# A change to a kernel

A Trainium2 kernel in raw Bass. Each change is traced through the code before it is run; then its result is given, and at the end why.

## The inputs

From the reference program:

~~~python
D_MODEL = 1024
BATCH = 1
SEQ = 256
DEPTH = 2
HEAD_DIM = 64
D_FF = 2816
MACARON_WEIGHT = 0.5
NORM_EPS = 1e-6
QBLK = 128
GATHER_QBLK = 16
NEG_INF = -1e30
FORCE_SCORE = 1e9
REL_BUCKETS = 32
REL_MAX_DIST = 1024
A_SLOT = 0
C_SLOT = 8
D_SLOT = 16
REL_SLOTS = 24
A_HEADS = 8
A_KV_HEADS = 2
A_WINDOW = 128
B_HEADS = 8
MLA_Q_RANK = 256
MLA_KV_RANK = 128
MLA_NOPE = 64
MLA_ROPE = 32
MLA_V = 64
ROPE_THETA = 10000.0
C_HEADS = 8
C_KV_HEADS = 2
CMP_BLOCK = 32
CMP_STRIDE = 16
CMP_HIDDEN = 256
SEL_BLOCK = 64
SEL_TOPK = 8
NSA_WINDOW = 256
D_HEADS = 8
MOBA_BLOCK = 256
MOBA_TOPK = 3
AB_COLS = (A_HEADS * HEAD_DIM, A_KV_HEADS * HEAD_DIM, A_KV_HEADS * HEAD_DIM, MLA_Q_RANK, MLA_KV_RANK, MLA_ROPE)
CD_COLS = (C_HEADS * HEAD_DIM,) + (C_KV_HEADS * HEAD_DIM,) * 6 + (3 * C_HEADS,) + (D_HEADS * HEAD_DIM,) * 3
AB_OUT = A_HEADS * HEAD_DIM + B_HEADS * MLA_V
CD_OUT = C_HEADS * HEAD_DIM + D_HEADS * HEAD_DIM
kernel_name = 'hybrid_swa_mla_nsa_moba_macaron'
def setup_inputs(seed: int = 0) -> dict:
    key = jax.random.key(seed)
    keys = iter(jax.random.split(key, 64))
    def normal(shape, scale):
        return scale * jax.random.normal(next(keys), shape, jnp.float32)
    def dense(fan_in, fan_out):
        return normal((fan_in, fan_out), fan_in ** -0.5)
    def gain(n):
        return 1.0 + normal((n,), 0.05)
    def add_ffn(d, prefix):
        d[prefix + '_pre'] = gain(D_MODEL)
        d[prefix + '_post'] = gain(D_MODEL)
        d[prefix + '_wg'] = dense(D_MODEL, D_FF)
        d[prefix + '_wu'] = dense(D_MODEL, D_FF)
        d[prefix + '_wd'] = dense(D_FF, D_MODEL)
    d = {}
    d['x'] = normal((BATCH, SEQ, D_MODEL), 1.0)
    d['rel_bias_table'] = normal((REL_BUCKETS, REL_SLOTS), 0.3)
    add_ffn(d, 'l0_ffn1')
    d['l0_mix_pre'] = gain(D_MODEL)
    d['l0_mix_post'] = gain(D_MODEL)
    d['l0_w_in'] = dense(D_MODEL, sum(AB_COLS))
    d['l0_sinks'] = normal((A_HEADS,), 0.5)
    d['l0_mla_q_norm'] = gain(MLA_Q_RANK)
    d['l0_mla_w_uq'] = dense(MLA_Q_RANK, B_HEADS * (MLA_NOPE + MLA_ROPE))
    d['l0_mla_kv_norm'] = gain(MLA_KV_RANK)
    d['l0_mla_w_ukv'] = dense(MLA_KV_RANK, B_HEADS * (MLA_NOPE + MLA_V))
    d['l0_w_out'] = dense(AB_OUT, D_MODEL)
    add_ffn(d, 'l0_ffn2')
    add_ffn(d, 'l1_ffn1')
    d['l1_mix_pre'] = gain(D_MODEL)
    d['l1_mix_post'] = gain(D_MODEL)
    d['l1_w_in'] = dense(D_MODEL, sum(CD_COLS))
    d['l1_nsa_pe_k'] = normal((CMP_BLOCK, HEAD_DIM), 0.3)
    d['l1_nsa_pe_v'] = normal((CMP_BLOCK, HEAD_DIM), 0.3)
    d['l1_nsa_wk1'] = dense(CMP_BLOCK * HEAD_DIM, CMP_HIDDEN)
    d['l1_nsa_wk2'] = dense(CMP_HIDDEN, HEAD_DIM)
    d['l1_nsa_wv1'] = dense(CMP_BLOCK * HEAD_DIM, CMP_HIDDEN)
    d['l1_nsa_wv2'] = dense(CMP_HIDDEN, HEAD_DIM)
    d['l1_w_out'] = dense(CD_OUT, D_MODEL)
    add_ffn(d, 'l1_ffn2')
    return d
def setup_inputs(seed=0):
    import zlib
    import numpy as np
    out = dict(_drawn_inputs(seed))
    spreads = {}
    factors = {'l0_sinks': 7.022,
     'l0_ffn2_post': 3.419,
     'l1_ffn1_post': 3.712,
     'l1_nsa_pe_k': 5.097,
     'l1_ffn2_pre': 2.966,
     'l1_ffn2_post': 4.397,
     'l1_mix_post': 3.24}
    for name, (base, spread) in spreads.items():
        noise = np.random.default_rng([zlib.crc32(name.encode()), seed]).standard_normal(out[name].shape)
        drawn = base * np.exp(spread * noise) if base else spread * noise
        out[name] = jnp.asarray(drawn.astype(out[name].dtype))
    for name, factor in factors.items():
        out[name] = (out[name] * factor).astype(out[name].dtype)
    return out
~~~

## The kernel

This version passes the check below. Parts that the changes do not touch are left out, as marked.

~~~python
import math
from contextlib import ExitStack
import numpy as np
import concourse.bass as bass
from concourse import mybir
F32 = mybir.dt.float32
F32R = mybir.dt.float32r
ALU = mybir.AluOpType
ACT = mybir.ActivationFunctionType
AX = mybir.AxisListType.X
P = 128
SEQ = 256
TILES = SEQ // P
D = 1024
# ... lines 15 to 18 left out
HEAD = 64
HEADS = 8
BUCKETS, SLOTS, MAX_DIST = 32, 24, 1024
MLA_Q, MLA_KV, NOPE, ROPE = 256, 128, 64, 32
MLA_K = NOPE + ROPE
CMP_BLOCK, CMP_STRIDE, CMP_HID = 32, 16, 256
NCMP = (SEQ - CMP_BLOCK) // CMP_STRIDE + 1
CPAD = 16
# ... lines 27 to 29 left out
FC = FB // P
PEEL = 3
MAIN = KD * 512
DOWN = FC * D
# ... lines 34 to 47 left out
def trunk(nc, a, out):
# ... lines 49 to 67 left out
    job_base, n = {}, 0
    for name, k in job_counts:
        job_base[name] = n
# ... lines 71 to 87 left out
    ATT = {"swa": 0, "mla": 1, "slc": 2, "win": 3, "moba": 4}
    UNITS = TILES * HEADS
# ... lines 90 to 92 left out
    with ExitStack() as ctx:
        def sb(name, shape, dt=F32):
            return ctx.enter_context(nc.sbuf_tensor(name, shape, dt))
        def sem(name):
            return ctx.enter_context(nc.semaphore(name))
        ps = ctx.enter_context(nc.psum_tensor("ps", [P, 8, 512], F32))
# ... lines 99 to 104 stand in the diff
            pass
        down_lo = sb("down_lo", [P, DOWN], F32R)
        x = sb("x", [P, TILES, D])
        xn = sb("xn", [P, TILES, D])
        xt_hi = sb("xt_hi", [P, KD, SEQ], F32R)
        xt_lo = sb("xt_lo", [P, KD, SEQ], F32R)
        gpost = sb("gpost", [P, D])
        h = sb("h", [P, TILES, FB])
        with nc.sbuf_tensor("moba_k", [P, 4, SEQ], F32) as moba_k:
# ... lines 114 to 117 left out
        with nc.sbuf_tensor("end_hi", [P, DOWN], F32R) as end_hi, nc.sbuf_tensor("end_lo", [P, DOWN], F32R) as end_lo, \
                nc.sbuf_tensor("end_ht", [P, 2, FC, SEQ], F32R) as end_ht:
            pass
        heads = sb("heads", [P, 2 * DOWN])
        logit = sb("logit", [P, 3, SEQ])
# ... lines 123 to 136 left out
        low = sb("low", [P, len(ATT) * UNITS])
# ... lines 138 to 143 left out
        sink_exp = sb("sink_exp", [P, UNITS])
        gate = sb("gate", [P, TILES, 3 * HEADS])
        rope_cs = sb("rope_cs", [P, TILES, ROPE])
        w2k = sb("w2k", [P, 2, 2, HEAD])
        w2v = sb("w2v", [P, 2, HEAD])
        hid = sb("hid", [P, 2, 2 * NCMP])
# ... lines 150 to 157 stand in the diff
        end_ht_hi, end_ht_lo = end_ht[:, 0, :, :], end_ht[:, 1, :, :]
        grows0 = probt[0:8, 0, 0:P]
        stage = xn
        bias_rows = logit[0:SLOTS, :, :].rearrange("p t c -> p (t c)")[:, 0:ROW]
        attn = raw_down[:, :].rearrange("p (t c) -> p t c", t=TILES)
        latent = val2[:, :, :, :].rearrange("p t a c -> p t (a c)")[:, :, 0:MLA_KV + ROPE]
        mla_qt = bias[:, HEADS:2 * HEADS, :]
        mla_kt = qk
# ... lines 166 to 172 stand in the diff
        zk = logit[:, :, :].rearrange("p a b -> p (a b)")[:, 0:480].rearrange("p (m g c) -> p m g c", m=16, g=2)
        zv = probt[:, :, :].rearrange("p a b -> p (a b)")[:, 0:480].rearrange("p (m g c) -> p m g c", m=16, g=2)
        vcmp = h[:, :, :].rearrange("p g (a d) -> p g a d", a=4)
        branch = h[:, :, :].rearrange("p t c -> p (t c)").rearrange("p (h d) -> p h d", h=HEADS)
        def bias_of_slot(slot, keys):
            first = bias[:, slot, keys - 1:keys]
            return bass.AP(tensor=first.tensor, offset=first.offset, ap=[list(first.ap[0]), [-1, keys]])
        def score_bank(u):
            return ps[:, u % 3, :]
# ... lines 182 to 187 left out
        x_landed = [[sem(f"x_landed{t}_{part}") for part in range(2)] for t in range(TILES)]
        first_landed = [[sem(f"first_landed{n}_{i}") for i in range(m)] for n, m in enumerate(FIRST_PIECES)]
# ... lines 190 to 204 left out
        t_ready, t_hi, t_done = sem("t_ready"), sem("t_hi"), sem("t_done")
# ... lines 206 to 213 left out
        scores_ready, logits_ready, probs_ready = sem("scores_ready"), sem("logits_ready"), sem("probs_ready")
# ... lines 215 to 219 left out
        hid_ready, hid_done, hid_turned = sem("hid_ready"), sem("hid_done"), sem("hid_turned")
        hid_summed, hid_low = sem("hid_summed"), sem("hid_low")
# ... lines 222 to 227 stand in the diff
        stored = sem("stored")
        block = ctx.enter_context(nc.Block())
        scale_a = -HEAD ** -0.5
# ... lines 231 to 258 left out
        def pieces(n):
# ... lines 260 to 268 left out
            def part(half_no):
                lo, hi = half_no * MAIN // 2, (half_no + 1) * MAIN // 2
# ... lines 271 to 277 left out
        def cmp_view(t):
            return hid_rows[:, t, :, :, 0:CPAD].rearrange("p g a c -> p (g a) c")
# ... lines 280 to 291 left out
        MLA_TURNS = [(0, 0), (1, 0), (0, 2), (1, 2), (0, 4), (1, 4), (0, 6), (1, 6)]
        MLA_BANKS = (6, 1, 7, 0, 6, 7, 6, 7)
        def mla_bank(j):
            return ps[0:MLA_K, MLA_BANKS[j], :].rearrange("p (k t) -> p k t", k=2)
        t_banks = []
        for job in range(sum(k for _, k in job_counts)):
# ... lines 298 to 303 stand in the diff
            for part in range(2):
                cols = slice(part * 512, part * 512 + 512)
                queue.dma_start(x[:, t, cols], a["x"][0, t * P:(t + 1) * P, cols]).then_inc(x_landed[t][part], 16)
        def load_bias(queue, first, count, landed):
            src = bass.AP(tensor=rows_dram.tensor, offset=first * ROW, ap=[[1, P], [ROW, count], [1, SEQ]])
            queue.dma_start(bias[:, 0:count, :], src).then_inc(landed, 16)
        @block.sync
        def _(sp):
            def ffn_main(w, j, n):
# ... lines 313 to 316 left out
                for k in range(0, KD, size):
                    for i, part in enumerate(("wg", "wu")):
                        src = a[f"{w}_{part}"].rearrange("(k p) n -> p k n", p=P)[:, k:k + size, cols]
                        landed = first_landed[n][k // size] if early else main_landed[n % 2]
                        sp.dma_start(dst[:, k:k + size, i, :], src).then_inc(landed, 16)
            def ffn_down(w, j):
                rows = a[f"{w}_wd"].rearrange("(j c p) n -> j p c n", p=P, c=FC)
                src = rows[j] if isinstance(j, int) else rows[bass.ds(j, 1)].rearrange("o p c n -> (o p) c n")
                sp.dma_start(raw_down[:, :].rearrange("p (c n) -> p c n", c=FC), src).then_inc(down_landed, 16)
# ... lines 326 to 393 left out
        def _(pool):
# ... lines 395 to 415 left out
            for dst, src in loads:
                pool.dma_start(dst, src).then_inc(small_landed, 16)
# ... lines 418 to 437 left out
            def rope():
# ... lines 439 to 454 left out
                pool.wait_ge(logits_ready, UNITS)
                for t in range(TILES):
                    rope_op(pool.tensor_copy(mla_k[:, t, :, NOPE:MLA_K],
                                             k_rope[:, t, :].unsqueeze(1).to_broadcast([P, HEADS, ROPE])))
            zeroed = [0]
            def zero_q(buf):
                for i in range(2):
# ... lines 462 to 473 stand in the diff
                    pool.wait_ge(main_hi, 2 * n + 1 + i)
                    pool.tensor_tensor(part(w_lo), part(raw), part(w_hi).bitcast(F32), ALU.subtract).then_inc(main_lo, 1)
# ... lines 476 to 481 left out
            def add_branch(count, heads_out):
                for t in range(TILES):
                    pool.wait_ge(head_out, heads_out + t + 1)
                    dst = attn[:, t, 0:512].rearrange("p (h d) -> p h d", h=HEADS)
                    pool.tensor_tensor(dst, dst, branch, ALU.add).then_inc(branch_added, 1)
                    pool.wait_ge(branch_added, count + t + 1)
            lat = rstd_base["lat"]
            for r in range(n_rstd):
# ... lines 490 to 502 left out
                    split_both(n + 1)
# ... lines 504 to 513 stand in the diff
                size = D if not lat <= r < lat + 4 else (MLA_Q if r < lat + 2 else MLA_KV)
                c = ss_of[r]
                if ss_of.get(r + 1, n_ss) == c + 2:
                    pool.wait_ge(ss_ready, c + 2)
                    pool.tensor_scalar(meansq[:, r:r + 1], sumsq[:, c:c + 1], sumsq[:, c + 1:c + 2], D * EPS, ALU.add,
                                       ALU.add).then_inc(ms_ready, 1)
# ... lines 520 to 526 left out
        def _(act):
# ... lines 528 to 540 left out
            def split_main(n, g=lambda c, k: c, which=(0, 1)):
                act.wait_ge(main_landed[n % 2], g(landed_value(n), 32))
                wait_block_used(act, n - 2, g)
                for i in which:
                    part = pieces(n)[i]
                    act.activation(part(w_hi), part(raw), ACT.Copy).then_inc(main_hi, 1)
            def split_late(n):
                act.wait_ge(main_landed[n % 2], landed_value(n))
                wait_block_used(act, n - 2)
                for i in range(2):
                    part = first_piece(n % 2, i)
                    act.activation(part(w_hi), part(raw), ACT.Copy).then_inc((first_hi, main_hi)[i], 1)
                part = pieces(n)[1]
                act.activation(part(w_hi), part(raw), ACT.Copy).then_inc(main_hi, 1)
            def split_first(n, i):
                act.wait_ge(first_landed[n][i], 32)
                part = first_piece(n, i)
                act.activation(part(w_hi), part(raw), ACT.Copy).then_inc((first_hi, main_hi)[i % 2], 1)
            def turned_hi(name, t, gain=None, groups=range(len(XT_GROUPS))):
                base = TURNS[name]
                for i in groups:
                    group = XT_GROUPS[i]
                    act.wait_ge(xt_ready, 8 * base + 4 * t + i + 1)
                    for k in group:
                        kw = {} if gain is None else {"scale": gcol[:, gain + k:gain + k + 1]}
# ... lines 566 to 673 left out
            def project_out(j0, s_no, copies, tiles=range(TILES)):
                for t in tiles:
                    r = rstd_base[f"pre{s_no}"] + t
                    act.wait_ge(rstd_ready, r + 1)
                    act.wait_ge(proj_ready, j0 + t + 1)
                    for dst, src in copies(t):
                        act.activation(dst, src, ACT.Copy, scale=rstd[:, r:r + 1]).then_inc(proj_out, 1)
# ... lines 681 to 714 left out
            for k in range(3):
                job = job_base["lat"] + k
# ... lines 717 to 724 left out
            job = job_base["qa"] + 1
            by_pair = qk[:, HEADS // 2:HEADS, :].rearrange("p (k par) c -> p par k c", par=2)
            act.wait_ge(q_zeroed, 2)
            act.wait_ge(t_ready, job + 1)
# ... lines 729 to 731 left out
            ins.then_inc(t_done, 1)
            act.wait_ge(rstd_ready, lat + 4)
            for b in range(2):
                act.wait_ge(up_ready, 3 + b)
                act.activation(mla_q[:, 1, 4 * b:4 * b + 4, :], ps[:, 4 + b, 0:384].rearrange("p (h c) -> p h c", h=4),
                               ACT.Copy, scale=rstd[:, lat + 1:lat + 2]).then_inc(proj_out, 1)
            exps("swa")
            split_main(n0 + 4)
            def latent_kv(t, b, values):
                scale = rstd[:, lat + 2 + t:lat + 3 + t]
                kv = ps[:, 2 + 2 * t + b, :].rearrange("p (h c) -> p h c", h=4)
                if values:
                    act.activation(val[:, t, 256 * b:256 * b + 256].rearrange("p (h c) -> p h c", h=4),
                                   kv[:, :, NOPE:2 * NOPE], ACT.Copy, scale=scale).then_inc(proj_out, 1)
# ... lines 746 to 748 left out
            def turned_mla(j):
                _, hh = MLA_TURNS[j]
                act.wait_ge(mla_turned, j + 1)
                act.activation(mla_kt[0:MLA_K, hh:hh + 2, :], mla_bank(j), ACT.Copy).then_inc(mla_k_done, 1)
# ... lines 753 to 760 left out
            exps("mla", aside={0: lambda: turned_mla(5), 2: lambda: turned_mla(7)})
            turned_hi("out0", 0)
            act.wait_ge(pv_ready, 2 * UNITS)
# ... lines 764 to 770 left out
            j0 = proj_base["w_in1"]
            split_main(n0 + 1, which=(1,))
            project_out(j0, 4, lambda t: [(stage[:, t, 512:896], ps[:, 4 + t, 0:384]),
                                          (val2[:, t, 0, :], ps[:, 4 + t, 384:512])])
            split_main(n0 + 2)
            project_out(j0 + 2, 4, lambda t: [(stage[:, t, 0:512], ps[:, 2 + t, :])], tiles=(0,))
# ... lines 777 to 790 stand in the diff
            silu_hidden(0)
# ... lines 792 to 797 stand in the diff
            silu_hidden(1)
            act.wait_ge(t_ready, job_base["kw"] + 1)
            project_out(j0 + 8, 4, lambda t: [(stage[:, t, 512:1024], ps[:, 4 + t, :])], tiles=(0,))
            for t in range(TILES):
# ... lines 802 to 808 stand in the diff
            project_out(j0 + 10, 4, lambda t: [(val[:, t, :], ps[:, 2 + t, :])], tiles=(0,))
            for i in range(2):
                job = job_base["kd"] + i
                act.wait_ge(t_ready, job + 1)
                act.wait_ge(t_done, job)
                act.activation(moba_k[:, 2 * i:2 * i + 2, :], t_bank_two(job), ACT.Copy).then_inc(t_done, 1)
            project_out(j0 + 10, 4, lambda t: [(val[:, t, :], ps[:, 2 + t, :])], tiles=(1,))
            exps("slc", "win", "moba")
            turned_hi("out1", 0)
            act.wait_ge(pv_ready, UNITS * len(ATT))
# ... lines 819 to 823 left out
        def _(pe):
            def mm(dst, lhs, rhs, start, stop):
                return pe.matmul(dst, lhs, rhs, start=start, stop=stop, skip_group_check=True)
# ... lines 827 to 830 left out
            def turn(job, parts):
                in_bank = [j for j in range(job) if t_banks[j] == t_banks[job]]
                if in_bank:
                    pe.wait_ge(t_done, in_bank[-1] + 1)
                for dst, src in parts:
                    ins = pe.transpose(dst, src, ident[0:src.shape[0], 0:src.shape[0]])
                ins.then_inc(t_ready, 1)
# ... lines 838 to 887 left out
            def ffn(u, s_no, aside=None):
# ... lines 889 to 910 left out
                def rows_product(jc, t, part, operands):
                    hi, lo, w_down_hi, w_down_lo = operands
# ... lines 913 to 975 left out
            def attention(*parts, turned=None, aside={}):
                base = UNITS * ATT[parts[0][0]]
                count = UNITS * len(parts)
                def scores(u):
# ... lines 980 to 982 left out
                    if u == UNITS * ATT["mla"] + 1:
                        pe.wait_ge(proj_out, OUT["up"][0] + 3)
                    _, q_of, k_of, _ = parts[(u - base) // UNITS]
                    t, hh = u % UNITS // HEADS, u % HEADS
                    if u >= 3:
# ... lines 988 to 995 stand in the diff
                    if u in (1, 2):
                        pe.wait_ge(proj_out, OUT["up"][0] - 2 + u)
                    if u == UNITS * ATT["mla"]:
                        pe.wait_ge(proj_out, OUT["up"][1])
                    if u == UNITS * ATT["slc"]:
# ... lines 1001 to 1007 left out
                def values(u):
                    name, _, _, v_of = parts[(u - base) // UNITS]
                    t, hh = u % UNITS // HEADS, u % HEADS
                    pe.wait_ge(pt_copied, u + 1)
                    if u == UNITS * ATT["slc"]:
                        pe.wait_ge(t_done, job_base["kd"] + 2)
# ... lines 1014 to 1071 left out
            pe.wait_ge(t_done, job_base["lat"] + 3)
            pe.wait_ge(main_lo, 2 * n + 1)
            for t in range(TILES):
                for b in range(2):
                    if t == 0 and b == 1:
                        turn_queries()
                    for k in range(2):
                        cols = slice(k * 768 + b * 384, k * 768 + b * 384 + 384)
                        ins = three(ps[:, 2 + 2 * t + b, 0:384], lat_hi[:, k, t * P:(t + 1) * P],
                                    lat_lo[:, k, t * P:(t + 1) * P], w_hi[:, n % 2, cols], w_lo[:, n % 2, cols],
# ... lines 1082 to 1088 stand in the diff
            pe.wait_ge(main_lo, 2 * n + 2)
            for b in range(2):
                for t in range(TILES):
                    cols = slice(1536 + b * 512, 1536 + b * 512 + 512)
                    three(ps[:, 2 + 2 * t + b, :], lat_hi[:, 2, t * P:(t + 1) * P], lat_lo[:, 2, t * P:(t + 1) * P],
                          w_hi[:, n % 2, cols], w_lo[:, n % 2, cols], True, True).then_inc(up_ready, 1)
            pe.wait_ge(head_out, OUT_BEFORE["mla"])
            pe.wait_ge(rope_step, ROPE_Q)
            def turn_mla(j):
                i, hh = MLA_TURNS[j]
                src = (mla_q, mla_k)[i]
# ... lines 1100 to 1105 left out
                for k in range(2):
                    for t in range(TILES):
                        ins = pe.transpose(mla_bank(j)[:, k, t * P:(t + 1) * P], src[:, t, hh + k, :], ident[:, :])
                ins.then_inc(mla_turned, 1)
            turn_mla(0)
            pe.wait_ge(rope_step, ROPE_ALL)
            pe.wait_ge(proj_out, OUT["up"][0] + 2)
# ... lines 1113 to 1119 stand in the diff
            ffn(2, 3)
            n0 = first_block["l1_mix"]
            j0 = proj_base["w_in1"]
            project(n0, j0 + 0, 512, 4, s_no=4)
# ... lines 1124 to 1154 left out
            project(n0 + 4, j0 + 6, 512, 2, between=turn_window_keys_and_hidden)
            pe.wait_ge(t_done, job_base["kw"] + 1)
            hidden(1, n0 + 5, 6)
            pe.wait_ge(hid_spread, 1)
            for c in range(2):
# ... lines 1160 to 1171 stand in the diff
            pe.wait_ge(hid_spread, 5)
            for g in range(2):
                for c in range(2):
                    ins = mm(ps[:, 6, g * HEAD:(g + 1) * HEAD], hid_cols[:, c, g, :, :].rearrange("p a c -> p (a c)"),
                             w2v[:, c, :], c == 0, c == 1)
            ins.then_inc(cmp_kv_ready, 1)
            def turn_compressed_probs_and_q():
                for t in range(TILES):
                    pe.wait_ge(cmp_p_ready, t + 1)
                    for g in range(2):
# ... lines 1182 to 1188 stand in the diff
                turn_four("kd", 512)
            def compressed_values(t):
                pe.wait_ge(t_done, job_base["kd"] + 2)
                pe.wait_ge(cmp_t_done, t + 1)
                for g in range(2):
                    ins = mm(ps[:, 6 + t, g * 256:(g + 1) * 256], probt[:, t, g * P:(g + 1) * P],
                             vcmp[:, g, :, :].rearrange("p a d -> p (a d)"), True, True)
                ins.then_inc(cmp_o_ready, 1)
            pe.wait_ge(proj_out, OUT["w_in1"][3])
# ... lines 1198 to 1208 stand in the diff
            ffn(3, 5)
        @block.vector
        def _(dve):
            outs = [0]
            shares = [0]
            def split_main(n, hi=None, which=(0, 1)):
                for i in which:
                    part = pieces(n)[i]
                    dve.wait_ge(main_hi, (2 * n + 1 if hi is None else hi) + i)
                    dve.tensor_tensor(part(w_lo), part(raw), part(w_hi).bitcast(F32), ALU.subtract).then_inc(main_lo, 1)
# ... lines 1219 to 1230 left out
            def turned_lo(name, t, gain=None, chunks=range(KD)):
                for k in chunks:
# ... lines 1233 to 1235 left out
                    hi = xt_hi[:, k, t * P:(t + 1) * P].bitcast(F32)
                    lo = xt_lo[:, k, t * P:(t + 1) * P]
# ... lines 1238 to 1243 left out
            def turned_plain(name, count, dst, scale=1.0):
                for k in range(count):
                    job = job_base[name] + k
                    dve.wait_ge(t_ready, job + 1)
                    dve.tensor_scalar(dst(k), t_bank(job), scale, None, ALU.mult).then_inc(t_done, 1)
            def turned_q(name, half_of, slots_of, jobs=range(2)):
                for i in jobs:
                    job = job_base[name] + i
                    dve.wait_ge(t_ready, job + 1)
                    for par in range(2):
                        rows = slice(64 * half_of(i, par), 64 * half_of(i, par) + 64)
                        ins = dve.tensor_scalar(slots_of(i, par)[rows, :, :], t_bank_two(job)[64 * par:64 * par + 64, :, :],
                                                scale_a, None, ALU.mult)
                    ins.then_inc(t_done, 1)
# ... lines 1258 to 1370 left out
            def attention(*parts, turned=None, aside={}):
                base = UNITS * ATT[parts[0][0]]
                count = UNITS * len(parts)
                def logits(u):
                    name, bias_of, _ = parts[(u - base) // UNITS]
                    t, hh = u % UNITS // HEADS, u % HEADS
                    keys = P * (t + 1)
                    dve.wait_ge(scores_ready, u + 1)
                    if u >= 6:
                        dve.wait_ge(pt_ready, u - 5)
                    first = neg_sinks[:, hh:hh + 1] if name == "swa" else 3.0e38
                    dve.tensor_tensor_reduce(prob_slot(u)[:, 0:keys], score_bank(u)[:, 0:keys],
                                             bias_of(hh, keys), 1.0, first, ALU.add, ALU.min,
                                             low[:, u:u + 1]).then_inc(logits_ready, 1)
                    if name == "swa" and hh == HEADS - 1:
                        dve.wait_ge(logits_ready, u + 1)
                        cols = slice(u + 1 - HEADS, u + 1)
                        dve.tensor_tensor(sink_exp[:, cols], low[:, cols], sinks[:, :], ALU.add).then_inc(sink_added, 1)
                def copy(u):
                    keys = P * (u % UNITS // HEADS + 1)
                    dve.wait_ge(pt_ready, u + 1)
                    if u >= 4:
                        dve.wait_ge(pv_ready, u - 3)
                    dve.tensor_copy(probt_slot(u)[:, 0:keys], turned_bank(u)[:, 0:keys]).then_inc(pt_copied, 1)
                for n in range(count + LAG_V + 1):
                    if n < count:
                        logits(base + n)
                    if n in aside:
                        aside[n]()
                    if LAG_T <= n < count + LAG_T:
                        copy(base + n - LAG_T)
                        summed = n - LAG_T + 1
                        if summed % HEADS == 0:
                            parts[(summed - 1) // UNITS][2][0]((summed // HEADS - 1) % TILES)
                    if turned and n == count + LAG_T:
                        turned_lo(turned, 0)
                    done = n - LAG_V
                    if done > 0 and done % HEADS == 0:
                        dve.wait_ge(pv_ready, base + done)
                        parts[(done - 1) // UNITS][2][1]((done // HEADS - 1) % TILES)
# ... lines 1411 to 1467 left out
            for k in range(3):
                job = job_base["lat"] + k
# ... lines 1470 to 1478 left out
            for b in range(2):
                dve.wait_ge(up_ready, 1 + b)
                dve.tensor_scalar(mla_q[:, 0, 4 * b:4 * b + 4, :], ps[:, 2 + b, 0:384].rearrange("p (h c) -> p h c", h=4),
                                  rstd[:, lat:lat + 1], None, ALU.mult).then_inc(up_q_out, 1)
# ... lines 1483 to 1486 left out
            def latent_kv(t, values):
                dve.wait_ge(up_ready, 7 + t)
                kv = ps[:, 3 + 2 * t, :].rearrange("p (h c) -> p h c", h=4)
                if values:
                    dst, src = val[:, t, 256:512].rearrange("p (h c) -> p h c", h=4), kv[:, :, NOPE:2 * NOPE]
                else:
                    dst, src = mla_k[:, t, 4:8, 0:NOPE], kv[:, :, 0:NOPE]
                dve.tensor_scalar(dst, src, rstd[:, lat + 2 + t:lat + 3 + t], None, ALU.mult).then_inc(kv_out, 1)
            def turned_mla(j):
                _, hh = MLA_TURNS[j]
# ... lines 1497 to 1517 left out
            def add_places(i, z):
                job = job_base[("kvk", "kvv")[i]]
                dve.wait_ge(t_ready, job + 1)
                pe_cols = gcol[:, (G_PEK, G_PEV)[i]:(G_PEK, G_PEV)[i] + 16]
                for par in range(2):
                    for g in range(2):
                        rows = slice(64 * par, 64 * par + 64)
                        src = t_bank(job)[64 * g:64 * g + 64, :]
                        src = bass.AP(tensor=src.tensor, offset=src.offset + par,
# ... lines 1527 to 1544 stand in the diff
            z_low(1, zv)
            def sum_hidden(i, bank):
                dve.wait_ge(hid_ready, i + 1)
                dve.tensor_copy(logit[0:2 * NCMP, 2, :], ps[32:32 + 2 * NCMP, bank, 0:CMP_HID]).then_inc(hid_low, 1)
                dve.wait_ge(hid_low, i + 1)
                dve.tensor_tensor(logit[0:2 * NCMP, i, :], ps[0:2 * NCMP, bank, 0:CMP_HID], logit[0:2 * NCMP, 2, :],
# ... lines 1551 to 1571 stand in the diff
            dve.wait_ge(vcmp_zero, 2)
            for c in range(2):
                for g in range(2):
                    at = (2 * c + g) * NCMP
                    dve.tensor_copy(hid_cols[:, c, g, :, 0:NCMP],
                                    ps[:, 7, at:at + NCMP].unsqueeze(1).to_broadcast([P, 4, NCMP])).then_inc(hid_spread, 1)
            dve.wait_ge(const_step, N_CONST)
# ... lines 1579 to 1589 stand in the diff
            dve.tensor_scalar(gate[:, :, :], gate[:, :, :], 1.0, None, ALU.add).then_inc(gate_done, 1)
            dve.wait_ge(gate_done, 1)
            dve.reciprocal(gate[:, :, :], gate[:, :, :]).then_inc(gate_done, 1)
            dve.wait_ge(gate_done, 2)
            for t in range(TILES):
# ... lines 1595 to 1597 left out
                dve.tensor_tensor(cmp_view(t), cmp_view(t), ok, ALU.mult).then_inc(cmp_p_ready, 1)
# ... lines 1599 to 1601 left out
            for j in range(4):
                rows = slice(32 * j, 32 * j + 32)
                dve.tensor_copy(vcmp[rows, :, j, :], ps[rows, 6, 0:2 * HEAD].rearrange("p (g d) -> p g d", g=2))\
                   .then_inc(cmp_kv_done, 1)
            split_main(n0 + 8)
# ... lines 1607 to 1613 stand in the diff
                dve.wait_ge(cmp_o_ready, t + 1)
                outs[0] += 1
                dve.tensor_tensor(attn[:, t, 0:512].rearrange("p (h d) -> p h d", h=HEADS), head_bank(t),
                                  spread(cmp_sum[:, t, :], [P, HEADS, HEAD]), ALU.mult).then_inc(head_out, 1)
            dve.wait_ge(bias_landed, 16)
            attention(("slc", lambda hh, keys: bias_of_slot(hh, keys), finish_plain("slc", 0, gate_no=1, add=True)),
# ... lines 1620 to 1654 left out
~~~

## The check

Each version is built for the chip and then run in the instruction-level simulator with its race detector on. The run must end, and the outputs must be finite and agree with the reference within bounds. A version can fail by a data race, a semaphore race, a deadlock, NaN or inf, wrong values, a read of memory that it has not written, or a refusal by the build. The simulator fills memory that was never written with NaN and refuses most reads of bytes that still belong to an earlier tile.

## Change 1, to the kernel above

~~~diff
--- before.py
+++ after.py
@@ -99,6 +99,8 @@
         raw = sb("raw", [P, 2, MAIN])
         w_hi = sb("w_hi", [P, 2, MAIN], F32R)
         w_lo = sb("w_lo", [P, 2, MAIN], F32R)
+        with nc.sbuf_tensor("sel_k", [P, DOWN], F32R) as sel_k:
+            pass
         raw_down = sb("raw_down", [P, DOWN])
         down_hi = sb("down_hi", [P, DOWN], F32R)
         with nc.sbuf_tensor("moba_q", [P, 8, SEQ], F32) as moba_q:
@@ -150,8 +152,6 @@
         ROW = SEQ + P
         rows_dram = nc.dram_tensor("bias_rows", [SLOTS, ROW], F32, kind="Internal").ap()
         qk = heads[:, 0:10 * SEQ].rearrange("p (s c) -> p s c", s=10)
-        pair_q = qk[:, 0:4, :]
-        pair_keys = qk[:, 4:8, :].rearrange("p (m g) c -> p g m c", g=2)
         val = heads[:, 10 * SEQ:14 * SEQ].rearrange("p (t c) -> p t c", t=TILES)
         val2 = heads[:, 14 * SEQ:16 * SEQ].rearrange("p (t a c) -> p t a c", t=TILES, a=2)
         raw_end = xn[:, :, :].rearrange("p t c -> p (t c)")
@@ -166,7 +166,12 @@
         lat_hi = down_hi[:, 0:3 * SEQ].rearrange("p (k t) -> p k t", k=3)
         lat_lo = down_lo[:, 0:3 * SEQ].rearrange("p (k t) -> p k t", k=3)
         hid_rows = gpost[:, 0:512].rearrange("p (a b j c) -> p a b j c", a=2, b=2, j=4)
-        kcmp = gpost[:, 512:512 + 2 * CPAD]
+        mix_q = end_hi[:, :].rearrange("p (s c) -> p s c", s=HEADS)
+        sel_keys = sel_k[:, :].rearrange("p (low c) -> p low c", low=2)[:, :, 512:1024]\
+            .rearrange("p low (g c) -> p low g c", g=2)
+        win_keys = down_hi[:, 0:4 * SEQ].rearrange("p (low g c) -> p low g c", low=2, g=2)
+        kcmp = end_ht[:, 0, 0, 0:4 * CPAD].rearrange("p (g low c) -> p g low c", g=2, low=2)
+        kcmp_zero = logit[:, 0, 0:4 * CPAD]
         hid_cols = probt[:, 0:2, :].rearrange("p a b -> p (a b)").rearrange("p (a b j c) -> p a b j c", a=2, b=2, j=4)
         mla_q = xn[:, :, 0:HEADS * MLA_K].rearrange("p t (h c) -> p t h c", h=HEADS)
         mla_k = bias[:, 0:6, :].rearrange("p a b -> p (a b)").rearrange("p (t h c) -> p t h c", t=TILES, h=HEADS)
@@ -222,6 +227,7 @@
         hid_spread, hid_zero = sem("hid_spread"), sem("hid_zero")
         cmp_kv_ready, cmp_kv_done, vcmp_zero = sem("cmp_kv_ready"), sem("cmp_kv_done"), sem("vcmp_zero")
         cmp_s_ready, cmp_step, cmp_e, cmp_p_ready = sem("cmp_s_ready"), sem("cmp_step"), sem("cmp_e"), sem("cmp_p_ready")
+        mix_hi, mix_doubled, kcmp_hi = sem("mix_hi"), sem("mix_doubled"), sem("kcmp_hi")
         neg_sinks_ready, q_zeroed = sem("neg_sinks_ready"), sem("q_zeroed")
         cmp_t_ready, cmp_t_done, cmp_o_ready = sem("cmp_t_ready"), sem("cmp_t_done"), sem("cmp_o_ready")
         gate_exp, gate_done = sem("gate_exp"), sem("gate_done")
@@ -298,6 +304,10 @@
             t_banks.append(SPARE_BANKS.get(job, 6 + sum(j not in SPARE_BANKS for j in range(job)) % 2))
         def t_bank(job):
             return ps[:, t_banks[job], 0:SEQ]
+        def mixed_q(i, par):
+            rows, others = slice(64 * par, 64 * par + 64), slice(64 * (1 - par), 64 * (2 - par))
+            slots = mix_q.rearrange("p (i k par) c -> p i par k c", i=2, par=2)[:, i, par, :, :]
+            return t_bank_two(job_base["qc"] + i)[rows, :, :], slots[rows, :, :], slots[others, :, :]
         def t_bank_two(job):
             return ps[:, t_banks[job], :].rearrange("p (k t) -> p k t", k=2)
         def load_x(queue, t):
@@ -462,12 +472,15 @@
                     pool.memset(buf[64 * (1 - i):64 * (2 - i), 4 * i:4 * i + 4, :], 0.0).then_inc(q_zeroed, 1)
                     zeroed[0] += 1
                     pool.wait_ge(q_zeroed, zeroed[0])
-            def zero_other_keys():
-                for g in range(2):
-                    others = slice(64 * (1 - g), 64 * (2 - g))
-                    pool.memset(pair_keys[others, g, :, :], 0.0).then_inc(q_zeroed, 1)
-                    zeroed[0] += 1
-                    pool.wait_ge(q_zeroed, zeroed[0])
+            def double_keys(name, keys, hi):
+                for part in range(2):
+                    for g in range(2):
+                        rows, others = slice(64 * g, 64 * g + 64), slice(64 * (1 - g), 64 * (2 - g))
+                        pool.wait_ge(*((mix_hi, hi + g), (t_done, job_base[name] + 1))[part])
+                        pool.tensor_copy(keys[others, part, g, :], keys[rows, part, g, :]).then_inc(mix_doubled, 1)
+                        doubled[0] += 1
+                        pool.wait_ge(mix_doubled, doubled[0])
+            doubled = [0]
             def split_low(n):
                 pool.wait_ge(main_lo, 2 * n)
                 for i, part in enumerate(pieces(n)):
@@ -504,10 +517,11 @@
                 if r == rstd_base["post4"]:
                     pool.wait_ge(rstd_ready, r)
                     pool.wait_ge(x_new, 4 * 4)
-                    pool.memset(gpost[:, 0:512 + 2 * CPAD], 0.0).then_inc(hid_zero, 1)
+                    pool.memset(gpost[:, 0:512], 0.0).then_inc(hid_zero, 1)
                     pool.wait_ge(hid_zero, 1)
-                    zero_other_keys()
                     zero_q(moba_q)
+                    double_keys("ks", sel_keys, 1)
+                    double_keys("kw", win_keys, 7)
                     add_branch(0, OUT_BEFORE["slc"])
                     add_branch(2, OUT_BEFORE["win"])
                     split_both(first_block["l1_mix"] + len(MIX1_BLOCKS) + 1)
@@ -777,14 +791,27 @@
             def z_high(i, z):
                 act.wait_ge(t_done, job_base[("kvk", "kvv")[i]] + 1)
                 act.activation(z_part(i, 0), z, ACT.Copy).then_inc(z_hi, 1)
+            def keys_hi(name, keys):
+                act.wait_ge(t_ready, job_base[name] + 1)
+                for g in range(2):
+                    rows = slice(64 * g, 64 * g + 64)
+                    act.activation(keys[rows, 0, g, :], t_bank(job_base[name])[rows, :], ACT.Copy).then_inc(mix_hi, 1)
+            keys_hi("ks", sel_keys)
             z_high(0, zk)
             split_main(n0 + 3)
             project_out(j0 + 2, 4, lambda t: [(stage[:, t, 0:512], ps[:, 2 + t, :])], tiles=(1,))
             z_high(1, zv)
             split_main(n0 + 4)
-            project_out(j0 + 4, 4, lambda t: [(stage[:, t, 896:1024], ps[:, 4 + t, 0:P]),
-                                              (val2[:, t, 1, :], ps[:, 4 + t, P:2 * P]),
-                                              (gate[:, t, :], ps[:, 4 + t, 2 * P:2 * P + 24])])
+            window_and_gates = lambda t: [(stage[:, t, 896:1024], ps[:, 4 + t, 0:P]),
+                                          (val2[:, t, 1, :], ps[:, 4 + t, P:2 * P]),
+                                          (gate[:, t, :], ps[:, 4 + t, 2 * P:2 * P + 24])]
+            project_out(j0 + 4, 4, window_and_gates, tiles=(0,))
+            for i in range(2):
+                act.wait_ge(t_ready, job_base["qc"] + i + 1)
+                for par in range(2):
+                    src, hi, _ = mixed_q(i, par)
+                    act.activation(hi, src, ACT.Copy, scale=scale_a).then_inc(mix_hi, 1)
+            project_out(j0 + 4, 4, window_and_gates, tiles=(1,))
             def silu_hidden(i):
                 act.wait_ge(hid_summed, i + 1)
                 act.activation(logit[0:2 * NCMP, i, :], logit[0:2 * NCMP, i, :], ACT.Silu).then_inc(hid_done, 1)
@@ -792,6 +819,7 @@
             split_main(n0 + 5)
             act.wait_ge(t_ready, job_base["qc"] + 2)
             project_out(j0 + 6, 4, lambda t: [(stage[:, t, 0:512], ps[:, 2 + t, :])], tiles=(0,))
+            keys_hi("kw", win_keys)
             split_late(n0 + 6)
             project_out(j0 + 6, 4, lambda t: [(stage[:, t, 0:512], ps[:, 2 + t, :])], tiles=(1,))
             split_main(n0 + 7)
@@ -802,7 +830,7 @@
                 act.wait_ge(proj_out, OUT["w_in1"][2])
                 act.activation(gate[:, t, :], gate[:, t, :], ACT.Exp, scale=-1.0).then_inc(gate_exp, 1)
             for t in range(TILES):
-                act.wait_ge(cmp_step, 3 * t + 3)
+                act.wait_ge(cmp_step, 4 * t + 4)
                 act.activation(cmp_view(t), cmp_view(t), ACT.Exp, scale=-1.0).then_inc(cmp_e, 1)
             project_out(j0 + 8, 4, lambda t: [(stage[:, t, 512:1024], ps[:, 4 + t, :])], tiles=(1,))
             split_main(n0 + 8)
@@ -988,8 +1016,15 @@
                         pe.wait_ge(logits_ready, u - 2)
                     if u == 2:
                         pe.wait_ge(up_q_out, 2)
-                    mm(score_bank(u)[:, 0:P * (t + 1)], q_of(hh)[:, t * P:(t + 1) * P], k_of(hh)[:, 0:P * (t + 1)],
-                       True, True).then_inc(scores_ready, 1)
+                    if u == UNITS * ATT["slc"]:
+                        pe.wait_ge(mix_doubled, 4)
+                    if u == UNITS * ATT["win"]:
+                        pe.wait_ge(mix_doubled, 8)
+                    keys = k_of(hh)
+                    for i, part in enumerate(keys):
+                        ins = mm(score_bank(u)[:, 0:P * (t + 1)], q_of(hh)[:, t * P:(t + 1) * P], part[:, 0:P * (t + 1)],
+                                 i == 0, i == len(keys) - 1)
+                    ins.then_inc(scores_ready, 1)
                 def turn_probs(u):
                     t = u % UNITS // HEADS
                     pe.wait_ge(probs_ready, u + 1)
@@ -1082,7 +1117,7 @@
                                     k == 0, k == 1)
                     ins.then_inc(up_ready, 1)
             pe.wait_ge(t_done, job_base["qa"] + 2)
-            attention(("swa", lambda hh: qk[:, hh, :], lambda hh: qk[:, 8, :],
+            attention(("swa", lambda hh: qk[:, hh, :], lambda hh: (qk[:, 8, :],),
                        lambda kt, hh: stage[:, kt, 896 + HEAD * (hh // 4):896 + HEAD * (hh // 4) + HEAD]))
             pe.wait_ge(pt_copied, UNITS)
             pe.wait_ge(logits_ready, UNITS)
@@ -1113,7 +1148,7 @@
             for j in range(1, 4):
                 turn_mla(j)
             mla_aside = {0: lambda: turn_mla(4), 1: lambda: turn_mla(5), 2: lambda: turn_mla(6), 3: lambda: turn_mla(7)}
-            attention(("mla", lambda hh: mla_qt[0:MLA_K, hh, :], lambda hh: mla_kt[0:MLA_K, hh, :],
+            attention(("mla", lambda hh: mla_qt[0:MLA_K, hh, :], lambda hh: (mla_kt[0:MLA_K, hh, :],),
                        lambda kt, hh: val[:, kt, hh * HEAD:(hh + 1) * HEAD]), turned="out0", aside=mla_aside)
             w_out("out0", n0 + 4, 1, OUT_BEFORE["slc0"])
             ffn(1, 2)
@@ -1160,12 +1195,11 @@
                 ins = mm(ps[:, 0, 0:2 * NCMP], w2k[:, c, :, :].rearrange("p a d -> p (a d)"), hid[:, c, :], c == 0, c == 1)
             ins.then_inc(cmp_kv_ready, 1)
             def compressed_scores_and_hidden():
-                pe.wait_ge(cmp_kv_done, 2)
+                pe.wait_ge(cmp_kv_done, 1)
                 for t in range(TILES):
-                    by_head = ps[:, t, 0:HEADS * CPAD].rearrange("p (g i c) -> p i g c", g=2, c=CPAD)
-                    for i in range(HEADS // 2):
-                        ins = mm(by_head[:, i, :, :], pair_q[:, i, t * P:(t + 1) * P],
-                                 kcmp.rearrange("p (g c) -> p g c", g=2), True, True)
+                    for hh in range(HEADS):
+                        ins = mm(ps[:, t, 2 * CPAD * hh:2 * CPAD * (hh + 1)], mix_q[:, hh, t * P:(t + 1) * P],
+                                 kcmp[:, hh // 4, :, :].rearrange("p low c -> p (low c)"), True, True)
                     ins.then_inc(cmp_s_ready, 1)
                 turn_hidden(1, 7)
             project(n0 + 6, j0 + 8, 512, 4, between=compressed_scores_and_hidden)
@@ -1182,7 +1216,7 @@
                         ins = pe.transpose(ps[:, t, g * P:(g + 1) * P],
                                            hid_rows[:, t, g, :, :].rearrange("p a c -> p (a c)"), ident[:, :])
                     ins.then_inc(cmp_t_ready, 1)
-                pe.wait_ge(cmp_kv_done, 6)
+                pe.wait_ge(cmp_kv_done, 5)
                 turn_four("qd", 0)
             def turn_last_keys():
                 pe.wait_ge(proj_out, OUT["w_in1"][4])
@@ -1198,11 +1232,11 @@
             project(n0 + 7, j0 + 10, 512, 2, between=turn_compressed_probs_and_q,
                     beside={5: turn_last_keys})
             pe.wait_ge(proj_out, OUT["w_in1"][5] - 1)
-            attention(("slc", lambda hh: pair_q[:, hh % 4, :], lambda hh: pair_keys[:, hh // 4, 0, :],
+            attention(("slc", lambda hh: mix_q[:, hh, :], lambda hh: (sel_keys[:, 0, hh // 4, :], sel_keys[:, 1, hh // 4, :]),
                        lambda kt, hh: val2[:, kt, 0, HEAD * (hh // 4):HEAD * (hh // 4) + HEAD]),
-                      ("win", lambda hh: pair_q[:, hh % 4, :], lambda hh: pair_keys[:, hh // 4, 1, :],
+                      ("win", lambda hh: mix_q[:, hh, :], lambda hh: (win_keys[:, 0, hh // 4, :], win_keys[:, 1, hh // 4, :]),
                        lambda kt, hh: val2[:, kt, 1, HEAD * (hh // 4):HEAD * (hh // 4) + HEAD]),
-                      ("moba", lambda hh: moba_q[:, 4 * (hh % 2) + hh // 2, :], lambda hh: moba_k[:, hh // 2, :],
+                      ("moba", lambda hh: moba_q[:, 4 * (hh % 2) + hh // 2, :], lambda hh: (moba_k[:, hh // 2, :],),
                        lambda kt, hh: val[:, kt, hh * HEAD:(hh + 1) * HEAD]), turned="out1",
                       aside={0: lambda: compressed_values(0), 1: lambda: compressed_values(1)})
             w_out("out1", n0 + 8, 4, OUT_BEFORE["end"])
@@ -1527,18 +1561,19 @@
                                       ap=[list(src.ap[0]), [2, 16], [CMP_STRIDE, NCMP]])
                         ins = dve.tensor_tensor(z[rows, :, g, :], src, spread(pe_cols[rows, :], [64, 16, NCMP]), ALU.add)
                 ins.then_inc(t_done, 1)
-            def turned_keys(name, m):
+            def keys_lo(name, keys, hi):
                 job = job_base[name]
-                dve.wait_ge(t_ready, job + 1)
                 for g in range(2):
                     rows = slice(64 * g, 64 * g + 64)
-                    ins = dve.tensor_copy(pair_keys[rows, g, m, :], t_bank(job)[rows, :])
+                    dve.wait_ge(mix_hi, hi + g)
+                    ins = dve.tensor_tensor(keys[rows, 1, g, :], t_bank(job)[rows, :], keys[rows, 0, g, :].bitcast(F32),
+                                            ALU.subtract)
                 ins.then_inc(t_done, 1)
             def z_low(i, z):
                 dve.wait_ge(z_hi, i + 1)
                 dve.tensor_tensor(z_part(i, 1), z, z_part(i, 0).bitcast(F32), ALU.subtract).then_inc(z_lo, 1)
             add_places(0, zk)
-            turned_keys("ks", 0)
+            keys_lo("ks", sel_keys, 1)
             z_low(0, zk)
             add_places(1, zv)
             split_main(n0 + 3)
@@ -1551,21 +1586,27 @@
                                   ALU.add).then_inc(hid_summed, 1)
             sum_hidden(0, 0)
             split_main(n0 + 4)
-            dve.wait_ge(q_zeroed, 4)
-            pairs = pair_q.rearrange("p (k par) c -> p par k c", par=2)
-            turned_q("qc", lambda i, par: i, lambda i, par: pairs[:, par, :, :])
+            for i in range(2):
+                for par in range(2):
+                    src, hi, lo = mixed_q(i, par)
+                    dve.wait_ge(mix_hi, 2 * i + par + 3)
+                    ins = dve.scalar_tensor_tensor(lo, src, scale_a, hi.bitcast(F32), ALU.mult, ALU.subtract)
+                ins.then_inc(t_done, 1)
             dve.memset(vcmp, 0.0).then_inc(vcmp_zero, 1)
             dve.memset(hid_cols[:, :, :, :, :], 0.0).then_inc(vcmp_zero, 1)
-            turned_keys("kw", 1)
             dve.wait_ge(hid_turned, 1)
             dve.tensor_copy(hid[:, :, :], ps[:, 1, 0:4 * NCMP].rearrange("p (c r) -> p c r", c=2)).then_inc(hid_spread, 1)
+            keys_lo("kw", win_keys, 7)
+            dve.memset(kcmp_zero, 0.0).then_inc(kcmp_hi, 1)
             split_main(n0 + 5)
             split_late(n0 + 6)
             dve.wait_ge(cmp_kv_ready, 1)
-            dve.wait_ge(hid_zero, 1)
-            for g in range(2):
-                rows = slice(64 * g, 64 * g + 64)
-                dve.tensor_copy(kcmp[rows, g * CPAD:g * CPAD + NCMP], ps[rows, 0, g * NCMP:(g + 1) * NCMP]).then_inc(cmp_kv_done, 1)
+            dve.wait_ge(kcmp_hi, 1)
+            src = ps[:, 0, 0:2 * NCMP].rearrange("p (g c) -> p g c", g=2)
+            dve.tensor_copy(kcmp[:, :, 0, 0:NCMP], src).then_inc(kcmp_hi, 1)
+            dve.wait_ge(kcmp_hi, 2)
+            dve.tensor_tensor(kcmp[:, :, 1, 0:NCMP], src, kcmp[:, :, 0, 0:NCMP].bitcast(F32), ALU.subtract)\
+               .then_inc(cmp_kv_done, 1)
             sum_hidden(1, 6)
             split_main(n0 + 7)
             dve.wait_ge(hid_turned, 2)
@@ -1579,11 +1620,13 @@
             for t in range(TILES):
                 dve.wait_ge(cmp_s_ready, t + 1)
                 off = cmp_off[:, t, :].unsqueeze(1).to_broadcast([P, HEADS, CPAD])
-                dve.tensor_tensor(cmp_view(t), ps[:, t, 0:HEADS * CPAD].rearrange("p (q c) -> p q c", c=CPAD), off,
-                                  ALU.add).then_inc(cmp_step, 1)
-                dve.wait_ge(cmp_step, 3 * t + 1)
+                sums = ps[:, t, 0:2 * HEADS * CPAD].rearrange("p (q low c) -> p low q c", low=2, c=CPAD)
+                dve.tensor_tensor(cmp_view(t), sums[:, 0, :, :], off, ALU.add).then_inc(cmp_step, 1)
+                dve.wait_ge(cmp_step, 4 * t + 1)
+                dve.tensor_tensor(cmp_view(t), cmp_view(t), sums[:, 1, :, :], ALU.add).then_inc(cmp_step, 1)
+                dve.wait_ge(cmp_step, 4 * t + 2)
                 dve.tensor_reduce(cmp_low[:, t, :], cmp_view(t), AX, ALU.min).then_inc(cmp_step, 1)
-                dve.wait_ge(cmp_step, 3 * t + 2)
+                dve.wait_ge(cmp_step, 4 * t + 3)
                 dve.tensor_tensor(cmp_view(t), cmp_view(t), spread(cmp_low[:, t, :], [P, HEADS, CPAD]), ALU.subtract)\
                    .then_inc(cmp_step, 1)
             dve.wait_ge(gate_exp, 2)
@@ -1607,7 +1650,7 @@
             for t in range(TILES):
                 dve.wait_ge(cmp_t_ready, t + 1)
                 dve.tensor_copy(probt[:, t, :], ps[:, t, 0:SEQ]).then_inc(cmp_t_done, 1)
-            dve.wait_ge(q_zeroed, 6)
+            dve.wait_ge(q_zeroed, 4)
             turned_q("qd", lambda i, par: par, lambda i, par: moba_q[:, 4 * par + 2 * i:4 * par + 2 * i + 2, :])
             dve.wait_ge(d_lo, 6 * FBLOCKS)
             def compressed_out(t):
~~~

### Trace

1. The diff, in order.
 - `sel_k` is a scoped tensor released just before `raw_down`, so it names `raw_down`'s bytes.
 - `pair_q` and `pair_keys` go.
 - New views: `mix_q` (`end_hi`), `sel_keys`, `win_keys` (`down_hi` 0:1024), `kcmp` (`end_ht`, 64 columns) and `kcmp_zero` (`logit`). `kcmp` leaves `gpost`.
 - New semaphores `mix_hi`, `mix_doubled`, `kcmp_hi`; new helper `mixed_q`.
 - Pool: `zero_other_keys` becomes `double_keys`; the `gpost` memset shrinks to 0:512.
 - ACT: `keys_hi`, query highs, `project_out(j0 + 4)` cut by tile, `cmp_step` wait 4t+4.
 - PE: waits on `mix_doubled`, a score loop over key parts, 16 compressed products, `cmp_kv_done` 1 and 5.
 - DVE: `keys_lo`, query lows, new `kcmp` code, four `cmp_step` increments per tile, `q_zeroed` 4. `wait_ge(q_zeroed, 4)` before qc and `wait_ge(hid_zero, 1)` are removed.

2. Sizes. `vcmp` splits `h`'s last axis into 4 × 64, so FB = 256, FC = 2 and DOWN = 2048. `mix_q` has 8 slots of 256 columns. `heads` has 4096 columns: `qk` 0:2560, `val` 2560:3584, `val2` 3584:4096. `end_hi` covers `heads` 0:2048, so `mix_q` lies on `qk` slots 0 to 7 and misses `val`. `end_lo` ends where `heads` ends, so `end_ht` starts at `logit`, and `kcmp` and `kcmp_zero` are the same 64 columns. No space grows.

3. Does `sel_keys` collide with `attn`? It takes columns 512:1024 and 1536:2048 of `raw_down`, that is `attn[:, t, 512:1024]`. The compressed and slc outputs use `attn[:, t, 0:512]`. The other half is left for moba, whose scores PE issues after all slc scores. Earlier `raw_down` traffic precedes `ks`, since `ks` needs the projection of the stream that `ffn(2)` produced. No collision.

4. `win_keys` shares `down_hi` with whatever else is there. `z_part` is defined in omitted lines, so whether it touches `down_hi` 0:1024 cannot be settled.

5. Arithmetic of queries. `mixed_q(i, par)` picks head 4i + 2k + par. The old map was slot 2k + par in half i, used as `hh % 4` and `hh // 4`; the same head. Rows `64 * par` hold hi, the other 64 hold `src * scale_a - hi`. With keys on both halves, part 0 gives q_hi·k_hi + q_lo·k_hi and part 1 the same with k_lo. The score is complete. The `scalar_tensor_tensor` has one PSUM input and one SBUF input, which the PSUM page's single-PSUM-input rule allows.

6. Counts of `mix_hi`: ks 1, 2; qc 3, 4, 5, 6; kw 7, 8, all by ACT in order. DVE waits 1, 2, then `2 * i + par + 3` = 3, 4, 5, 6, then 7, 8. Pool waits 1, 2 and 7, 8. `t_done` still gets one increment per job. `mix_doubled` reaches 4 and 8, which match the two PE waits. `q_zeroed` now ends at 2 + 2 = 4, matching the DVE wait. `cmp_kv_done` is 1 and then 1 + 4 = 5. `cmp_step`: t=0 gives 1..4 and t=1 gives 5..8; ACT waits 4 and 8. All agree.

7. Can ACT and DVE collide in a bank? While ACT reads rows 64:128 of a qc bank for par=1, DVE may read rows 0:64 for par=0. The Trainium skill's PSUM page says different quadrants of one bank run clean. Closed by the row slices.

8. Deadlock by `double_keys` on Pool? It blocks until `t_done` of kw, but the next Pool work, `add_branch(0, OUT_BEFORE["slc"])`, already waits for slc outputs. No earlier party needs Pool meanwhile; the two `mix_doubled` waits sit inside the slc and win scores. Each Pool copy waits for the previous through `mix_doubled`, so cross-core visibility holds too.

9. `kcmp`. The memset follows `wait_ge(hid_turned, 1)`, after PE has read `logit` slot 0. `sum_hidden(1, 6)` touches slots 1 and 2 only. The memset increments `kcmp_hi` to 1, the copy to 2, each waited. Column 15 stays zero, so all 32 columns per head are written. PE overwrites bank 0 only after `cmp_kv_done` 1, which follows DVE's last read of it. Clean.

10. Compressed sums: 8 heads × 32 = 256 columns, `(q low c)` gives q = 8, and `cmp_view(t)` is [P, 8, 16]. Shapes match.

11. The removed `hid_zero` wait. Pool still runs `pool.memset(gpost[:, 0:512], 0.0).then_inc(hid_zero, 1)`, and `hid_rows` is `gpost[:, 0:512]`. `cmp_view(t)` is `hid_rows[:, t, :, :, 0:CPAD]`, and DVE writes it in `dve.tensor_tensor(cmp_view(t), sums[:, 0, :, :], off, ALU.add)`. What orders that write after the memset? Formerly `dve.wait_ge(hid_zero, 1)`, passed before the `kcmp` copies, did. Its need looked tied to `kcmp`, but it also covered the other 512 columns.

12. Search for another path. The only printed wait left on `hid_zero` is Pool's own.
 - `q_zeroed`: counts 3 and 4 come after the memset, and the removed wait for 4 before qc would have ordered DVE. The surviving `wait_ge(q_zeroed, 4)` stands after the `cmp_t_done` copies, behind the compressed softmax.
 - `mix_doubled`: waited on by PE in the slc scores, later still.
 - `const_step`: its increments are not printed, but the `post4` block is printed whole from the memset to `split_both` and contains none.
 - `cmp_s_ready`: comes from PE, which there waits `cmp_kv_done`, a DVE count. `mix_hi` is an ACT count.
 - Pool's `main_lo` and `ms_ready` from that iteration come after `add_branch`, which waits for slc outputs.
 So no printed semaphore carries the memset to DVE before its write of `hid_rows[:, 0, :, :, 0:16]`.

13. The same gap on PE: `pe.transpose(..., hid_rows[:, t, g, :, :].rearrange("p a c -> p (a c)"), ...)` reads all 32 columns per head. Columns 16:32 are written only by the Pool memset. PE waits just `cmp_p_ready`, a DVE count, which no longer carries Pool's history. Two independent engines touch those bytes with nothing between them. The overview page of the Trainium skill says engines are ordered only through semaphores.

14. Weighing. In time the memset will likely land long before, so the numbers would be right; the fault is the missing order, which a race detector sees on any schedule. It is met first at the DVE write for t = 0 and again at the PE transposes. The residual doubt is an unseen DVE wait on Pool in omitted earlier lines and the unseen place of `z_part`. The forecast is a data race between Pool's `gpost` memset and DVE's `cmp_view` write.

Verdict before the run: it fails with a data race (chance of passing: 12 in 100).

### Result

The version read memory that it had not written, or went out of bounds.

~~~text
RuntimeError: Attempt to read data for sbuf tensor end_ht (id: 26) accessed memory that's potentially conflicting with
  - logit (line 95, 
~~~

## Trying a fix

The message, cut after `logit (line 95,`, says a read through `end_ht` met bytes that still belong to `logit`. `dve.memset(kcmp_zero, 0.0)` zeroes the 64 columns under the name `logit`. The two `kcmp` writes then name `end_ht` but cover only `0:NCMP`, 15 of every 16 columns. The compressed product reads `kcmp[:, hh // 4, :, :]`, all 32 columns, so columns 15, 31, 47 and 63 are still `logit`'s. The line that set this off is the memset through `kcmp_zero`. One repair is to write all 64 columns under the name `end_ht`. Copying zeros from `vcmp`, which DVE has already cleared, also keeps the F32R output form of the later copy. Steps 11 to 13 found a separate missing order: the removed `hid_zero` wait guarded `hid_rows` too, so it returns.

~~~diff
--- before.py
+++ after.py
@@ -172,5 +172,4 @@
         win_keys = down_hi[:, 0:4 * SEQ].rearrange("p (low g c) -> p low g c", low=2, g=2)
         kcmp = end_ht[:, 0, 0, 0:4 * CPAD].rearrange("p (g low c) -> p g low c", g=2, low=2)
-        kcmp_zero = logit[:, 0, 0:4 * CPAD]
         hid_cols = probt[:, 0:2, :].rearrange("p a b -> p (a b)").rearrange("p (a b j c) -> p a b j c", a=2, b=2, j=4)
         mla_q = xn[:, :, 0:HEADS * MLA_K].rearrange("p t (h c) -> p t h c", h=HEADS)
@@ -1598,9 +1597,11 @@
             dve.tensor_copy(hid[:, :, :], ps[:, 1, 0:4 * NCMP].rearrange("p (c r) -> p c r", c=2)).then_inc(hid_spread, 1)
             keys_lo("kw", win_keys, 7)
-            dve.memset(kcmp_zero, 0.0).then_inc(kcmp_hi, 1)
+            dve.wait_ge(vcmp_zero, 2)
+            dve.tensor_copy(kcmp, vcmp[:, :, 0:2, 0:CPAD]).then_inc(kcmp_hi, 1)
             split_main(n0 + 5)
             split_late(n0 + 6)
             dve.wait_ge(cmp_kv_ready, 1)
             dve.wait_ge(kcmp_hi, 1)
+            dve.wait_ge(hid_zero, 1)
             src = ps[:, 0, 0:2 * NCMP].rearrange("p (g c) -> p g c", g=2)
             dve.tensor_copy(kcmp[:, :, 0, 0:NCMP], src).then_inc(kcmp_hi, 1)
~~~

The copy has shape [P, 2, 2, 16] on both sides and gives every column of `kcmp` to `end_ht` before the partial writes. `vcmp_zero` reaches 2 just above, on DVE itself, and `kcmp_hi` keeps its counts 1 and 2. The `hid_zero` wait stands where the passing kernel had it, so a deadlock is unlikely. No space is added. The remaining risk is a fault the first one hid, above all the unprinted place of `z_part` beside `win_keys`. Chance of passing: 82 in 100.

The patched version passed the check.

The run confirms that the ownership refusal is gone and nothing else is refused; the patched version was not run on a chip. The copy puts the same zeros in the same 64 columns, so for that fault only the check is quieter. `vcmp_zero` 2 is more than the copy needs, since count 1 already covers `vcmp`. The `hid_zero` wait restores an order on `hid_rows`, but no run tested it alone. Of the change, only the removal of that wait and the memset through `kcmp_zero` are given up.

## Why change 1 failed

The rule is that most reads, the compressed product's here among them, may not touch bytes last written under another tensor; it comes from the message and the check's description. Before the change `kcmp` was a view of `gpost`, and Pool's memset zeroed it under that same name, so the padding never changed owner.

By the code, a chip would read the same zeros under either name, ordered by `kcmp_hi` and `cmp_kv_done`, so only the checker objects to this fault (not run).

The trace in hindsight. Step 9 went wrong. It wrote "Column 15 stays zero, so all 32 columns per head are written" and ended "Clean". It assumed that a write at the right address counts under any name. Step 2 already had the fact: "`kcmp` and `kcmp_zero` are the same 64 columns". Setting the names `logit` and `end_ht` beside the written `0:NCMP` would have shown it.

Steps 11 to 13 found a separate gap, the lost `dve.wait_ge(hid_zero, 1)` over `hid_rows`. The patched version puts that wait back, so it lacks the gap; no run shows the race, and left-out lines could hold another order. Even granting it, step 14's forecast put the race ahead of a fault that comes earlier: the compressed products read `kcmp` before `cmp_s_ready` lets DVE write `cmp_view`. Its claim that a detector sees the race "on any schedule" was unproved.

To carry over. When a change writes a buffer through one of two overlapping tensors and reads it through the other, check that every column later read, padding included, was last written under the name that the read uses, as this simulator demands of most reads.
